# A change to a kernel

A Trainium2 kernel in Tile for eight cores. Each change is traced through the code before it is run; then its result is given, and at the end why.

## The inputs

From the reference program:

~~~python
D_MODEL = 1024
BATCH = 1
SEQ = 512
DEPTH = 1
N_META = 16
CHUNK = 64
N_PAD = CHUNK - N_META
GLA_HEADS = 4
GLA_DK = 128
GLA_DV = 256
GLA_KEY = GLA_HEADS * GLA_DK
GLA_VAL = GLA_HEADS * GLA_DV
GATE_RANK = 16
GATE_TAU = 16.0
SSM_WIDTH = D_MODEL
SSM_GROUP = 16
SSM_GROUPS = SSM_WIDTH // SSM_GROUP
SSM_STATE = 64
D_FF = 4 * D_MODEL
EPS = 1e-6
Q_END = GLA_KEY
K_END = Q_END + GLA_KEY
V_END = K_END + GLA_VAL
R_END = V_END + GLA_VAL
A_END = R_END + GATE_RANK
U_END = A_END + SSM_WIDTH
G1_END = U_END + D_MODEL
IN_WIDTH = G1_END + D_MODEL
kernel_name = "hybrid_gla_s5_gated_block"
~~~

The reference program's inputs, by name, type and shape, before any split over the cores:

~~~text
x: bfloat16 [1, 512, 1024]
meta_tokens: bfloat16 [16, 1024]
g_mix_pre: bfloat16 [1, 1024]
w_in: bfloat16 [1, 1024, 6160]
w_gate_up: bfloat16 [1, 16, 512]
b_gate: bfloat16 [1, 512]
gla_norm_g: bfloat16 [1, 4, 256]
w_o_gla: bfloat16 [1, 1024, 1024]
a_re: bfloat16 [1, 64, 64]
a_im: bfloat16 [1, 64, 64]
log_step: bfloat16 [1, 64]
b_re: bfloat16 [1, 64, 64, 16]
b_im: bfloat16 [1, 64, 64, 16]
c_re: bfloat16 [1, 64, 16, 64]
c_im: bfloat16 [1, 64, 16, 64]
d_skip: bfloat16 [1, 1024]
w_glu: bfloat16 [1, 1024, 2048]
b_glu: bfloat16 [1, 2048]
w_out: bfloat16 [1, 1024, 1024]
g_mix_post: bfloat16 [1, 1024]
g_ffn_pre: bfloat16 [1, 1024]
w_ff1: bfloat16 [1, 1024, 4096]
w_ff2: bfloat16 [1, 4096, 1024]
g_ffn_post: bfloat16 [1, 1024]
~~~

## The kernel

This version passes the check below. Parts that the changes do not touch are left out, as marked.

~~~python
import math
import concourse.bass as bass
from concourse import mybir
from concourse.libnrt import PhysicalAddress, get_dma_mask_from_physical, logical_to_physical_core_id
P = 128
GROUPS = [list(range(8))]
ALL = ("core_a", "core_b", "hbm")
PAIR = ("core_a", "core_b")
def input_shard_spec():
    return {
        "x": (None, ALL, None),
        "w_gate_up": (None, None, PAIR),
        "b_gate": (None, PAIR),
        "gla_norm_g": (None, PAIR, "hbm"),
        "a_re": (None, ALL, None),
        "a_im": (None, ALL, None),
        "log_step": (None, ALL),
        "b_re": (None, ALL, None, None),
        "b_im": (None, ALL, None, None),
        "c_re": (None, ALL, None, None),
        "c_im": (None, ALL, None, None),
        "d_skip": (None, ALL),
# ... lines 23 to 25 left out
def kernel(tc, ins, outs):
    nc = tc.nc
    bf = mybir.dt.bfloat16
    f32 = mybir.dt.float32
    u16 = mybir.dt.uint16
    A = mybir.AluOpType
    AF = mybir.ActivationFunctionType
    X = mybir.AxisListType.X
    out = outs[0]
    V, S, G, T, SP = nc.vector, nc.scalar, nc.gpsimd, nc.tensor, nc.sync
    EPS = 1e-6
    TWO_PI = 2.0 * math.pi * (1.0 - 2.0e-7)
    MAGIC = 12582912.0
    def pos(s):
        return 2 * s if s < 4 else 15 - 2 * s
    with tc.sbuf_pool(name="sb", bufs=1) as pool, tc.psum_pool(name="ps", bufs=8) as pp:
        cnt = [0]
        def sb(shape, dt, name, tag=None):
            return pool.tile(shape, dt, name=name, tag=tag or name)
        def ps(shape=(P, 512), dt=f32, name=None):
            cnt[0] += 1
            return pp.tile(list(shape), dt, name=name or f"ps{cnt[0]}", tag="bank")
# ... lines 48 to 50 left out
        def after(inst, dep, why):
            tc.add_manual_dep(inst.ins, dep.ins.name,
                              mybir.DependencyInfo(mybir.DependencyClass.Sync, mybir.DependencyReason.DATA), reason=why)
        xT = sb([P, 4, 8, 2, 64], bf, "xT")
        xTf = [xT[:, q].rearrange("p r k t -> p r (k t)") for q in range(4)]
        ga = sb([P, 8, 512], bf, "ga")
        orr = sb([P, 8, 2, 64], bf, "orr")
# ... lines 58 to 64 left out
        S.dma_start(out=xo[64:80], in_=ins["meta_tokens"][:, :])
# ... lines 66 to 71 left out
        S.dma_start(out=prm[8:16].rearrange("g (f n) -> g f n", f=2), in_=ins["a_im"][0].unsqueeze(1).broadcast_to([8, 2, 64]))
        S.dma_start(out=prm[0:8].rearrange("g (f n) -> g f n", f=2), in_=ins["a_re"][0].unsqueeze(1).broadcast_to([8, 2, 64]))
        S.dma_start(out=prm[16:24].rearrange("g (s h) -> g s h", s=8), in_=ins["d_skip"][0].rearrange("(g h) -> g h", h=16).unsqueeze(1).broadcast_to([8, 8, 16]))
        ident = sb([P, P], bf, "ident")
        V.memset(ident[:], 0.0)
        G.affine_select(out=ident[:], in_=ident[:], pattern=[[-1, P]], compare_op=A.not_equal, fill=1.0, base=0, channel_multiplier=1)
        ls = sb([P, 8], bf, "ls")
        G.dma_start(out=ls[:], in_=ins["log_step"][0:1, :].broadcast_to([P, 8]))
# ... lines 80 to 87 left out
        G.dma_start(out=bgr[:], in_=ins["b_gate"][0:1, :])
        G.dma_start(out=prm2[16:17], in_=ins["gla_norm_g"][0])
        idp = sb([P, 8, 16], bf, "idp")
        for s_ in range(8):
            G.tensor_copy(idp[:, s_, :], ident[:, 16 * pos(s_):16 * pos(s_) + 16])
        def wload(name, start, n):
            t = sb([P, 8, n], bf, name)
            return t, SP.dma_start(out=t[:], in_=ins["w_in"][0, :, bass.ds(start, n)].rearrange("(k p) n -> p k n", p=P))
# ... lines 96 to 116 left out
        V.memset(sg[64:128], 1.0)
        nsg = sb([P, 2], f32, "nsg")
        for hf in range(2):
            for i, c in enumerate((1.0, TWO_PI)):
                V.memset(nsg[64 * hf:64 * hf + 64, i:i + 1], c * (1 - 2 * hf))
        rst = sb([P, 528], bf, "rst")
        V.memset(rst[:], 1.0)
        V.memset(rst[:, 0:1], 0.0)
        V.memset(rst[:, 16:528].rearrange("p (c t) -> p c t", t=64)[:, :, 0:1], 0.0)
        maskf = sb([P, 64], f32, "maskf")
        V.memset(maskf[:], 1.0)
# ... lines 128 to 134 left out
        mask = sb([P, 4, 64], u16, "mask")
        sq = sb([80, 1024], bf, "sq")
        ssx = sb([80, 2], f32, "ssx")
        S.activation(sq[:, 0:512], xo[:, 0:512], AF.Square, accum_out=ssx[:, 0:1])
        V.scalar_tensor_tensor(out=sq[:, 512:1024], in0=xo[:, 512:1024], scalar=1.0 / 1024, in1=xo[:, 512:1024], op0=A.mult, op1=A.mult, accum_out=ssx[:, 1:2])
        V.tensor_scalar(ssx[:, 1:2], ssx[:, 1:2], EPS, None, op0=A.add)
        V.memset(bbpad[:], 0.0)
        S.activation(ssx[:, 0:1], ssx[:, 0:1], AF.Ln, scale=1.0 / 1024, bias=ssx[:, 1:2])
        S.activation(ssx[:, 0:1], ssx[:, 0:1], AF.Exp, scale=-0.5)
        xn = sb([80, 1024], bf, "xn", "sq")
        ppm = ps((P, 32), bf)
        T.transpose(ppm[:], prm[:], ident[0:32, 0:32])
        prt = sb([P, 32], f32, "prt")
        ar, ai, dd, gpre = prt[:, 0:8], prt[:, 8:16], prt[:, 16:24], prt[:, 24:32]
        V.tensor_copy(prt[:], ppm[:])
        pxr = ps((P, 8, 64), bf)
        for k in range(8):
            T.transpose(pxr[:, k, :], xo[0:64, k * P:(k + 1) * P], ident[0:64, 0:64])
        xrT = sb([P, 8, 64], bf, "xrT")
        pw = ps()
        pt = [ps((P, 2, 80), bf) for q in range(4)]
        xs_ = sb([P, 8, 64], bf, "xs_")
        xTm = sb([P, 8, 16], bf, "xTm")
        for hf in range(2):
            V.tensor_scalar(xn[:, 512 * hf:512 * hf + 512], xo[:, 512 * hf:512 * hf + 512], ssx[:, 0:1], None, op0=A.mult)
            for q in (2 * hf, 2 * hf + 1):
                for j in range(2):
                    k = 2 * q + j
                    T.transpose(pt[q][:, j, :], xn[:, k * P:(k + 1) * P], ident[0:80, 0:80])
        def proj(w, n0=0, n=P):
            a_ = ps((n, 512))
            for k in range(8):
                T.matmul(a_[:], lhsT=w[:, k, n0:n0 + n], rhs=xT[:, k // 2, :, k % 2, :], start=(k == 0), stop=(k == 7))
            return a_
        def projm(w, n=P):
            a_ = ps((n, 16))
            for k in range(8):
                T.matmul(a_[:], lhsT=w[:, k, 0:n], rhs=xTm[:, k, :], start=(k == 0), stop=(k == 7))
            return a_
        def gather(dst, src, i):
            ca.remote_dma_broadcast_einops(dst, src, remote_sem=ca.sems[i], repeat="R p f -> S p R f")
            ca.wait_inc(ca.sems[i], 16, acquire=[dst])
        def a2a(dst, src, i):
            ca.remote_dma_broadcast_einops(dst, src, remote_sem=ca.sems[i], rearrange="R p S f -> S p R f")
            ca.wait_inc(ca.sems[i], 16, acquire=[dst])
# ... lines 180 to 184 left out
        V.tensor_copy(wa[:, :, 1, :], wa[:, :, 0, :])
        V.tensor_copy(ipad[:, :, 112:128], ident[:].rearrange("p (g h) -> p g h", h=16))
        for hf, (n1, n2) in enumerate((("b_re", "b_im"), ("b_im", "b_re"))):
            r = slice(hf * 64, hf * 64 + 64)
# ... lines 189 to 192 left out
        wv, _ = wload("wv", pid * 128 + 1024, 128)
        wr, _ = wload("wr", pid * 128 + 2048, 128)
        SP.dma_start(out=prm2[0:8], in_=ins["g_mix_post"][0].rearrange("(k p) -> k p", p=P))
        SP.dma_start(out=prm2[8:16], in_=ins["g_ffn_pre"][0].rearrange("(k p) -> k p", p=P))
# ... lines 197 to 219 left out
        prev = []
        def run_loads(n, dep=None):
            for i in range(n):
                o_, i_ = big.pop(0)
                d = SP.dma_start(out=o_, in_=i_)
                if i == 0 and dep is not None:
                    after(d, dep, "exchange first")
                prev.append(d)
                if len(prev) > 2:
                    after(d, prev[-3], "pace weight loads")
        run_loads(4)
        ddg = sb([P, 8, P], bf, "ddg")
        G.tensor_tensor(out=ddg[:], in0=idp[:].rearrange("p t h -> p (t h)").unsqueeze(1).broadcast_to([P, 8, P]), in1=dd.unsqueeze(2).broadcast_to([P, 8, P]), op=A.mult)
        dt_ = sb([P, 8], f32, "dt_")
        S.activation(dt_[:], ls[:], AF.Exp)
        S.copy(xrT[:], pxr[:])
        x1 = sb([P, 8], f32, "adt")
        V.tensor_tensor(out=x1[:], in0=ar, in1=dt_[:], op=A.mult)
        th = sb([P, 8], f32, "th")
        V.scalar_tensor_tensor(out=th[:], in0=ai, scalar=1.0 / (2 * math.pi), in1=dt_[:], op0=A.mult, op1=A.mult)
        magx = sb([P, 8, 17], f32, "magx")
        V.tensor_tensor(out=magx[:], in0=idx[:, 0:17].unsqueeze(1).broadcast_to([P, 8, 17]),
                        in1=x1[:].unsqueeze(2).broadcast_to([P, 8, 17]), op=A.mult)
        S.activation(magx[:], magx[:], AF.Exp)
        S.preload_act_table_set("silu_and_others")
        def frac(dst, src, tmp):
            V.tensor_scalar(tmp, src, MAGIC, -MAGIC, op0=A.add, op1=A.add)
            V.tensor_tensor(out=dst, in0=src, in1=tmp, op=A.subtract)
        t8a = sb([P, 8], f32, "t8a")
        frac(th[:], th[:], t8a[:])
        ang = sb([P, 8, 17], f32, "ang")
        angt = sb([P, 8, 17], f32, "angt")
        th8 = sb([P, 8], f32, "th8")
        V.tensor_scalar(th8[:], th[:], 8.0, None, op0=A.mult)
        V.tensor_tensor(out=ang[:], in0=idx[:, 0:17].unsqueeze(1).broadcast_to([P, 8, 17]),
                        in1=th[:].unsqueeze(2).broadcast_to([P, 8, 17]), op=A.mult)
        V.tensor_scalar(t8a[:], th8[:], MAGIC, -MAGIC, op0=A.add, op1=A.add)
        V.tensor_scalar(angt[:], ang[:], MAGIC, -MAGIC, op0=A.add, op1=A.add)
        V.tensor_tensor(out=th8[:], in0=th8[:], in1=t8a[:], op=A.subtract)
        V.tensor_tensor(out=ang[:], in0=ang[:], in1=angt[:], op=A.subtract)
        V.scalar_tensor_tensor(out=angt[:], in0=ang[:], scalar=-1.0, in1=ang[:], op0=A.mult, op1=A.max)
        sin1 = sb([P, 8, 17], f32, "sin1")
        cos1 = sb([P, 8, 17], f32, "cos1")
        S.activation(sin1[:], ang[:], AF.Sin, scale=TWO_PI)
        S.activation(cos1[:], angt[:], AF.Sin, scale=-TWO_PI, bias=hpi[:])
        ang2 = sb([P, 8, 67], f32, "ang2")
        ang2t = sb([P, 8, 67], f32, "ang2t")
        G.tensor_tensor(out=ang2[:], in0=idx[:, 17:84].unsqueeze(1).broadcast_to([P, 8, 67]),
                        in1=th8[:].unsqueeze(2).broadcast_to([P, 8, 67]), op=A.mult)
        d0 = sb([P, 8, 66], f32, "d0")
        G.tensor_copy(d0[:], magx[:, :, 8:9].broadcast_to([P, 8, 66]))
        G.memset(d0[:, :, 0:1], 0.0)
        for q in range(4):
            V.tensor_tensor(out=xTm[:, 2 * q:2 * q + 2], in0=pt[q][:, :, 64:80], in1=gpre[:, 2 * q:2 * q + 2].unsqueeze(2).broadcast_to([P, 2, 16]), op=A.mult)
        sq2 = sb([P, 2, 8], f32, "sq2")
        ari = prt[:, 0:16].rearrange("p (a g) -> p a g", a=2)
        V.tensor_tensor(out=sq2[:], in0=ari, in1=ari, op=A.mult)
        den = sb([P, 8], f32, "den")
        V.tensor_tensor(out=den[:], in0=sq2[:, 0], in1=sq2[:, 1], op=A.add)
        V.reciprocal(den[:], den[:])
        V.tensor_scalar(ang2t[:], ang2[:], MAGIC, -MAGIC, op0=A.add, op1=A.add)
        V.tensor_tensor(out=ang2[:], in0=ang2[:], in1=ang2t[:], op=A.subtract)
        mq = sb([P, 2, 2, 8], f32, "mq")
        V.tensor_tensor(out=mq[:, 0], in0=ari, in1=den[:].unsqueeze(1).broadcast_to([P, 2, 8]), op=A.mult)
        V.tensor_scalar(mq[:, 1, 0], mq[:, 0, 1], sg[:], -1.0, op0=A.mult, op1=A.mult)
        V.tensor_scalar(mq[:, 1, 1], mq[:, 0, 0], sg[:], None, op0=A.mult)
        V.scalar_tensor_tensor(out=ang2t[:], in0=ang2[:], scalar=-1.0, in1=ang2[:], op0=A.mult, op1=A.max)
        sint = sb([P, 8, 67], f32, "sint")
        cost = sb([P, 8, 67], f32, "cost")
        S.activation(sint[:], ang2[:], AF.Sin, scale=nsg[:, 1:2])
        S.activation(cost[:], ang2t[:], AF.Sin, scale=-TWO_PI, bias=hpi[:])
        G.tensor_copy(cld[:, 1, 0, :], cld[:, 0, 1, :])
        G.tensor_copy(cld[:, 1, 1, :], cld[:, 0, 0, :])
        G.tensor_scalar(wgu[:], wgu[:], -0.5, None, op0=A.mult)
        G.tensor_scalar(bgr[:], bgr[:], -1.0, None, op0=A.mult)
        ppm2 = ps((P, 19), bf)
        pc = ps((P, 2, P), bf)
        for i in range(6):
            T.matmul(pw[:], lhsT=ones[:], rhs=rst[:, 0:512], start=True, stop=True)
        pal, pu, pk = ps(), ps(), ps()
        pmm = ps((P, 3, 16))
        def alow(dst, k, r):
            a = 32 * (k % 4)
            T.matmul(dst[a:a + 32], lhsT=wa[:, k].rearrange("p a b -> p (a b)"), rhs=r, start=(k < 4), stop=(k >= 4), skip_group_check=True)
        for q in range(4):
            for w, a_ in ((wu, pu), (wk, pk)):
                for k in (2 * q, 2 * q + 1):
                    T.matmul(a_[:], lhsT=w[:, k, :], rhs=xT[:, q, :, k % 2, :], start=(k == 0), stop=(k == 7))
            if q == 2:
                T.transpose(pc[:, 0, :], cld[:, 0].rearrange("p a b -> p (a b)"), ident[:])
                T.transpose(pc[:, 1, :], cld[:, 1].rearrange("p a b -> p (a b)"), ident[:])
            if q == 0:
                for i, w in ((1, wu), (2, wk)):
                    for k in range(8):
                        T.matmul(pmm[:, i], lhsT=w[:, k, :], rhs=xTm[:, k, :], start=(k == 0), stop=(k == 7))
        uall = sb([P, 528], bf, "uall")
        S.copy(uall[:, 0:16], pmm[:, 1])
        S.copy(uall[:, 16:528], pu[:])
        pr = sb([P, 8, 17], f32, "pr")
        pi = sb([P, 8, 17], f32, "pi")
        V.tensor_tensor(out=pr[:], in0=magx[:], in1=cos1[:], op=A.mult)
        V.tensor_tensor(out=pi[:], in0=magx[:], in1=sin1[:], op=A.mult)
        prb_ = sb([P, 8, 17], bf, "prb_")
        pis = sb([P, 8, 17], bf, "pis")
        V.tensor_copy(prb_[:], pr[:])
        V.tensor_scalar(pis[:], pi[:], sg[:], None, op0=A.mult)
        prx = sb([P, 8, 8, 16], bf, "prx")
        pix = sb([P, 8, 8, 16], bf, "pix")
        S.copy(prx[:], prb_[:, :, 9:17].unsqueeze(3).broadcast_to([P, 8, 8, 16]))
        G.tensor_copy(pix[:], pis[:, :, 9:17].unsqueeze(3).broadcast_to([P, 8, 8, 16]))
        for k in range(8):
            alow(pmm[:, 0], k, xTm[:, k, :])
        for k in range(8):
            alow(pal, k, xT[:, k // 2, :, k % 2, :])
        al = sb([P, 528], bf, "al")
        km = sb([P, 16], bf, "km")
        S.copy(al[:, 0:16], pmm[:, 0])
        S.copy(al[:, 16:528], pal[:])
        S.copy(km[:], pmm[:, 2])
        u2 = sb([P, 8, 66], bf, "u2")
        pu2 = [ps((P, 2, 66)) for i in range(4)]
        for g2 in range(2):
            for s_ in range(8):
                o_ = 112 - 16 * pos(s_)
                for i in range(4):
                    r_ = slice(32 * i, 32 * i + 32)
                    T.matmul(pu2[i][:, g2, :], lhsT=ipad[r_, 2 * i + g2, o_:o_ + P], rhs=uall[r_, s_::8], start=(s_ == 0), stop=(s_ == 7))
        pg, pgm = ps(), ps((P, 16))
        T.matmul(pgm[:], lhsT=bgr[:], rhs=ones[0:1, 0:16], start=True, stop=False)
        T.matmul(pgm[:], lhsT=wgu[:], rhs=al[:, 0:16], start=False, stop=True)
        T.matmul(pg[:], lhsT=bgr[:], rhs=ones[0:1, :].unsqueeze(1).broadcast_to([1, 4, P]), start=True, stop=False)
        T.matmul(pg[:], lhsT=wgu[:], rhs=al[:, 16:528], start=False, stop=True)
        T.transpose(ppm2[:], prm2[:], ident[0:19, 0:19])
        pvt = proj(wv)
        zz = sb([P, 2, 8], f32, "zz")
        V.tensor_scalar(zz[:, 0], pr[:, :, 1], -1.0, None, op0=A.add)
        V.tensor_copy(zz[:, 1], pi[:, :, 1])
        pib = sb([P, 8, 9], bf, "pib")
        prs = sb([P, 8, 9], bf, "prs")
        for i in range(4):
            S.copy(u2[:, 2 * i:2 * i + 2, :], pu2[i][:])
        lg = sb([P, 528], f32, "lg")
        S.activation(lg[:, 0:16], pgm[:], AF.Abs)
        S.activation(lg[:, 16:528], pg[:], AF.Abs)
        S.preload_act_table_set("natural_log_exp_and_others")
        G.tensor_copy(pib[:], pi[:, :, 0:9])
        V.tensor_scalar(prs[:], pr[:, :, 0:9], sg[:], -1.0, op0=A.mult, op1=A.mult)
        V.tensor_tensor(out=mq[:], in0=mq[:], in1=zz[:].unsqueeze(1).broadcast_to([P, 2, 2, 8]), op=A.mult)
        fri = sb([P, 2, 8], f32, "fri")
        V.tensor_tensor(out=fri[:], in0=mq[:, :, 0], in1=mq[:, :, 1], op=A.add)
        def b4a(t, n):
            return t.unsqueeze(3).broadcast_to([P, 8, n, 16])
        def b4b(t, n):
            return t.unsqueeze(2).broadcast_to([P, 8, n, 16])
        cst = sb([P, 2, 8, 16], bf, "cst")
        V.tensor_copy(cst[:].rearrange("p a g h -> p (a g h)"), pc[:].rearrange("p a b -> p (a b)"))
        w1 = sb([P, 8, 9, 16], bf, "w1")
        w2 = sb([P, 8, 9, 16], bf, "w2")
        ew = epad[:].rearrange("p g (t h) -> p g t h", h=16)
        G.tensor_tensor(out=w1[:], in0=b4a(prs[:], 9), in1=b4b(cst[:, 0], 9), op=A.mult)
        c2 = sb([P, 8, 8, 16], bf, "c2")
        w3 = sb([P, 8, 8, 16], bf, "w3")
        w4 = sb([P, 8, 8, 16], bf, "w4")
        G.tensor_tensor(out=w3[:], in0=b4a(pis[:, :, 1:9], 8), in1=b4b(cst[:, 0], 8), op=A.mult)
        G.tensor_tensor(out=w4[:], in0=b4a(prb_[:, :, 1:9], 8), in1=b4b(cst[:, 1], 8), op=A.mult)
        mn = sb([P, 528], f32, "mn")
        S.activation(lg[:], lg[:], AF.Exp, scale=-1.0)
        S.activation(lg[:], lg[:], AF.Ln, bias=onesf[:])
        bbst = sb([P, 8, 16], bf, "bbst")
        bbsw = sb([P, 8, 16], bf, "bbsw")
        t16 = sb([P, 2, 2, 8, 16], f32, "t16")
        V.tensor_tensor(out=t16[:, 0], in0=bb2[:], in1=fri[:, 0].unsqueeze(1).unsqueeze(3).broadcast_to([P, 2, 8, 16]), op=A.mult)
        V.tensor_tensor(out=t16[:, 1], in0=bb2[:], in1=fri[:, 1].unsqueeze(1).unsqueeze(3).broadcast_to([P, 2, 8, 16]), op=A.mult)
        V.tensor_tensor(out=bbst[:], in0=t16[:, 0, 0], in1=t16[:, 1, 1], op=A.add)
        V.tensor_tensor(out=bbsw[:], in0=t16[:, 0, 1], in1=t16[:, 1, 0], op=A.subtract)
        bl = sb([P, 8, 8, 16], bf, "bl")
        w5 = sb([P, 8, 8, 16], bf, "w5")
        w6 = sb([P, 8, 8, 16], bf, "w6")
        V.tensor_tensor(out=w5[:], in0=prx[:], in1=b4b(bbst[:], 8), op=A.mult)
        V.tensor_tensor(out=w6[:], in0=pix[:], in1=b4b(bbsw[:], 8), op=A.mult)
        V.tensor_tensor(out=bl[:], in0=w5[:], in1=w6[:], op=A.add)
        V.tensor_copy(bbpad[:, :, 16:32], bbst[:])
        prt2 = sb([P, 19], f32, "prt2")
        V.tensor_copy(prt2[:], ppm2[:])
        gpost, gfpre, gn = prt2[:, 0:8], prt2[:, 8:16], prt2[:, 16:17]
        bga, bgb = prt2[:, 17:18], prt2[:, 18:19]
        nbg = sb([P, 1], f32, "nbg")
        V.tensor_scalar(nbg[:], bgb, -1.0, None, op0=A.mult)
        gnh = sb([P, 1], f32, "gnh")
        V.tensor_scalar(gnh[:], gn, 0.5, None, op0=A.mult)
        V.tensor_tensor(out=w2[:], in0=b4a(pib[:], 9), in1=b4b(cst[:, 1], 9), op=A.mult)
        vT = sb([P, 512], bf, "vT", "sq")
        S.copy(vT[:], pvt[:])
        pb = ps((P, 8, P), bf)
        for g in range(8):
            T.transpose(pb[:, g, :], bl[:, g].rearrange("p s h -> p (s h)"), ident[:])
        bm = sb([P, 8, P], bf, "bm")
        S.copy(bm[:], pb[:])
        prr = proj(wr)
        V.scalar_tensor_tensor(out=mn[:, 0:16], in0=pgm[:], scalar=0.0, in1=lg[:, 0:16], op0=A.max, op1=A.add)
        V.scalar_tensor_tensor(out=mn[:, 16:528], in0=pg[:], scalar=0.0, in1=lg[:, 16:528], op0=A.max, op1=A.add)
        bc = sb([P, 528], f32, "bc")
        V.tensor_tensor_scan(out=bc[:], data0=rst[:], data1=mn[:], initial=0.0, op0=A.mult, op1=A.add)
        bcm = bc[:, 16:528].rearrange("p (c t) -> p c t", t=64)
        df = sb([P, 528], f32, "df")
        V.tensor_tensor(out=df[:, 0:16], in0=bc[:, 0:16], in1=bc[:, 15:16].broadcast_to([P, 16]), op=A.subtract)
        V.tensor_tensor(out=df[:, 16:528].rearrange("p (c t) -> p c t", t=64), in0=bcm, in1=bcm[:, :, 32:33].broadcast_to([P, 8, 64]), op=A.subtract)
        G.tensor_tensor(out=ew, in0=w1[:], in1=w2[:], op=A.subtract)
        cs = sb([P, 9], f32, "cs")
        cst_ = sb([P, 8], f32, "cst_")
        G.tensor_tensor(out=cst_[:], in0=bcm[:, :, 63], in1=bcm[:, :, 32], op=A.subtract)
        G.tensor_tensor(out=cs[:, 0:7], in0=cst_[:, 0:7], in1=bcm[:, 1:8, 32], op=A.add)
        G.tensor_copy(cs[:, 7:8], bcm[:, 0, 32:33])
        G.tensor_tensor(out=c2[:], in0=w3[:], in1=w4[:], op=A.subtract)
        cosb = sb([P, 8, 64], bf, "cosb")
        sinb = sb([P, 8, 64], bf, "sinb")
        S.copy(cosb[:], cost[:, :, 1:65])
        S.activation(sinb[:], sint[:, :, 1:65], AF.Copy, scale=nsg[:, 0:1])
        pvpm = ps((16, P))
        for k in range(8):
            T.matmul(pvpm[:], lhsT=xTm[:, k, :], rhs=wv[:, k, :], start=(k == 0), stop=(k == 7))
        pvp = ps((P, 4, P), bf)
        for m in range(4):
            T.transpose(pvp[:, m, :], vT[:, m * P:(m + 1) * P], ident[:])
        vvm = sb([16, P], bf, "vvm")
        S.copy(vvm[:], pvpm[:])
        vv = sb([P, 4, P], bf, "vv")
        S.copy(vv[:], pvp[:])
        pvl = []
        for gh in range(2):
            pv = ps((P, 4, 66))
            pvs = ps((P, 4, 66))
            for g in range(4 * gh, 4 * gh + 4):
                T.matmul(pv[:, g % 4, :], lhsT=bm[:, g, :], rhs=u2[:, g, :], start=True, stop=True)
            for g in range(4 * gh, 4 * gh + 4):
                for hf in range(2):
                    T.matmul(pvs[64 * hf:64 * hf + 64, g % 4, :], lhsT=bm[:, g, 64 - 64 * hf:128 - 64 * hf], rhs=u2[:, g, :], start=True, stop=True)
            pvl.append((pv, pvs))
        rot = sb([P, 8, 66], bf, "rot")
        rt = sb([P, 8, 66], bf, "rt")
        for gh in range(2):
            g4 = slice(4 * gh, 4 * gh + 4)
            V.tensor_tensor(out=rot[:, g4], in0=pvl[gh][0][:], in1=cost[:, g4, 0:66], op=A.mult)
            V.tensor_tensor(out=rt[:, g4], in0=pvl[gh][1][:], in1=sint[:, g4, 0:66], op=A.mult)
        ek = sb([P, 528], f32, "ek")
        eq = sb([P, 512], f32, "eq", "k0")
        S.activation(ek[:], df[:], AF.Exp, scale=1.0 / 16)
        S.activation(eq[:], df[:, 16:528], AF.Exp, scale=-1.0 / 16)
        S.activation(cs[:, 0:8], cs[:, 0:8], AF.Exp, scale=-1.0 / 16)
        tm = sb([P, 8, P], bf, "tm")
        def tmat(gh):
            ptt = ps((P, 4, P))
            T.matmul(ptt[:].rearrange("p a b -> p (a b)"), lhsT=ident[:], rhs=ddg[:, 4 * gh:4 * gh + 4, :].rearrange("p a b -> p (a b)"), start=True, stop=False, skip_group_check=True)
            for g in range(4 * gh, 4 * gh + 4):
                for b, order in ((0, (0, 1, 2, 3)), (1, (3, 2, 1, 0))):
                    for a in order:
                        s_ = 7 - a if b else a
                        T.matmul(ptt[32 * a:32 * a + 32, g % 4, 16 * s_:], lhsT=bbpad[:, g, 16 - 16 * b:48 - 16 * b], rhs=epad[:, g, 0:P - 16 * s_],
                                 start=False, stop=(g % 4 == 3 and b == 1), skip_group_check=True)
            S.copy(tm[:, 4 * gh:4 * gh + 4, :], ptt[:])
        tmat(0)
        tmat(1)
        S.preload_act_table_set("gelu_apprx_tanh_and_others")
        pq = proj(wq)
        kTm = sb([P, 16], bf, "kTm")
        kT = sb([P, 512], bf, "kT")
        qT = sb([P, 512], bf, "qT")
        V.tensor_tensor(out=rot[:], in0=rot[:], in1=rt[:], op=A.add)
        ww = sb([P, 8, 66], bf, "ww")
        V.tensor_tensor_scan(out=ww[:].rearrange("p g c -> p (g c)"), data0=d0[:].rearrange("p g c -> p (g c)"),
                             data1=rot[:].rearrange("p g c -> p (g c)"), initial=0.0, op0=A.mult, op1=A.add)
        wc = sb([P, 8, 64], bf, "wc")
        wsn = sb([P, 8, 64], bf, "wsn")
        V.tensor_tensor(out=wc[:], in0=ww[:, :, 1:65], in1=cosb[:], op=A.mult)
        V.tensor_tensor(out=wsn[:], in0=ww[:, :, 1:65], in1=sinb[:], op=A.mult)
        V.tensor_tensor(out=kTm[:], in0=km[:], in1=ek[:, 0:16], op=A.mult)
        V.tensor_tensor(out=kT[:], in0=pk[:], in1=ek[:, 16:528], op=A.mult)
        V.scalar_tensor_tensor(out=qT[:], in0=pq[:], scalar=128.0 ** -0.5, in1=eq[:], op0=A.mult, op1=A.mult)
        for hf in range(2):
            G.affine_select(out=maskf[hf * 64:hf * 64 + 64], in_=maskf[hf * 64:hf * 64 + 64], pattern=[[1, 64]],
                            compare_op=A.is_ge, fill=0.0, base=0, channel_multiplier=-1)
        G.memset(sel[:], 0.0)
        G.tensor_copy(mask[:], maskf[:].unsqueeze(1).broadcast_to([P, 4, 64]))
        py = ps((P, 4, P))
        for g in range(8):
            o_ = py[(g // 4) * 64:(g // 4) * 64 + 64, g % 4, :]
            T.matmul(o_, lhsT=u2[:, g, 2:66], rhs=tm[:, g, :], start=True, stop=False)
            T.matmul(o_, lhsT=wc[:, g, :], rhs=epad[:, g, 16:144], start=False, stop=False)
            T.matmul(o_, lhsT=wsn[:, g, :], rhs=c2[:, g].rearrange("p t h -> p (t h)"), start=False, stop=True)
        yg = sb([P, 8, 4, 16], bf, "yg")
        S.activation(yg[:].rearrange("p t g h -> p g t h"), py[:].rearrange("p g (t h) -> p g t h", h=16), AF.Gelu_apprx_tanh)
        pkt = ps((P, 5, P), bf)
        for m in range(4):
            T.transpose(pkt[:, m, :], kT[:, m * P:(m + 1) * P], ident[:])
        T.transpose(pkt[0:16, 4, :], kTm[:], ident[:])
        kt = sb([P, 4, P], bf, "kt", "wk")
        ktm = sb([16, P], bf, "ktm")
# ... lines 517 to 519 left out
        for k in range(0, 1):
            T.matmul(pzg[:], lhsT=wzg[:, k, :], rhs=xT[:, k // 2, :, k % 2, :], start=(k == 0), stop=(k == 7))
        pyt = ps((P, 8, 64))
        for t in range(8):
            for g2 in range(2):
                h_ = slice(g2 * 64, g2 * 64 + 64)
                T.matmul(pyt[h_, t, :], lhsT=yg[h_, t].rearrange("p g h -> p (g h)"), rhs=ident[h_, h_], start=True, stop=True)
        gs = sb([P, 512], bf, "gs")
        evg = V.tensor_copy(gs[:].rearrange("p (c t) -> p t c", t=8), pyt[:])
        gather(ga[:], gs[:], 1)
        run_loads(2, evg)
        sil = sb([P, 512], f32, "sil", "k1")
        stb = sb([P, 8, P], bf, "stb", "ang2")
        ps0 = ps((P, P))
        T.matmul(ps0[:], lhsT=ktm[:], rhs=vvm[:], start=True, stop=True)
# ... lines 535 to 549 left out
        for k in range(1, 8):
            T.matmul(pzg[:], lhsT=wzg[:, k, :], rhs=xT[:, k // 2, :, k % 2, :], start=(k == 0), stop=(k == 7))
        S.activation(stb[:, 0, :], ps0[:], AF.Copy, scale=cs[:, 7:8])
        S.activation(sil[:], prr[:], AF.Tanh, scale=0.5)
        csr = cs[:, 0:8].rearrange("p (c two) -> p two c", two=2)
        for par in range(2):
# ... lines 556 to 558 left out
        for c in range(7):
            V.scalar_tensor_tensor(out=stb[:, c + 1, :], in0=stb[:, c, :], scalar=cs[:, c:c + 1], in1=stt[:, c, :], op0=A.mult, op1=A.add)
        V.scalar_tensor_tensor(out=sil[:], in0=sil[:], scalar=1.0, in1=prr[:], op0=A.add, op1=A.mult)
        tzg = sb([P, 512], f32, "tzg", "k2")
        zs_ = sb([P, 512], bf, "zs_")
        S.activation(tzg[:], pzg[:], AF.Tanh, scale=0.5)
        S.preload_act_table_set("natural_log_exp_and_others")
        V.tensor_scalar(zs_[:], tzg[:], 1.0, None, op0=A.add)
        a2a(zr_[:], zs_[:].rearrange("p (s t) -> p s t", t=64), 3)
        tb = sb([P, 512], f32, "tb", "k0")
        tzs = sb([P, 512], f32, "tzs", "mn")
        gph = sb([P, 8, 64], f32, "gph", "ang2t")
        V.tensor_scalar(gph[:], gpost.unsqueeze(2).broadcast_to([P, 8, 64]), 0.5, None, op0=A.mult)
        pzs = proj(wzs)
        hv = [slice(0, 256), slice(256, 512)]
        for h_ in hv:
            S.activation(tzs[:, h_], pzs[:, h_], AF.Exp, scale=-1.0)
        po = [ps((P, 4, 64)) for i in range(2)]
        for m in range(4):
# ... lines 578 to 592 left out
        for hf in (1, 0):
            c4 = slice(4 * hf, 4 * hf + 4)
            V.scalar_tensor_tensor(out=om[:, c4, 0, :], in0=sil[:, hf * 256:hf * 256 + 256].rearrange("p (s t) -> p s t", t=64), scalar=gnh[:],
                                   in1=po[hf][:], op0=A.mult, op1=A.mult)
        evo = S.copy(om[:, :, 1, :], pss[:].rearrange("p (s t) -> p s t", t=64))
        for h_ in hv:
            S.activation(tzs[:, h_], tzs[:, h_], AF.Ln, bias=onesf[:])
# ... lines 600 to 604 left out
        for h_ in hv:
            S.activation(tb[:, h_], pB[:, h_], AF.Exp, scale=-1.0, bias=nbg[:])
            S.activation(tb[:, h_], tb[:, h_], AF.Ln, bias=onesf[:])
        so = sb([P, 4, 64], f32, "so")
        V.tensor_tensor(out=so[:], in0=orr[:, 0::2, 1, :], in1=orr[:, 1::2, 1, :], op=A.add)
        S.activation(so[:], so[:], AF.Ln, scale=1.0 / 256, bias=epst[:])
        for h_ in hv:
            V.tensor_tensor(out=tb[:, h_], in0=tzs[:, h_], in1=tb[:, h_], op=A.add)
        ys = sb([P, 512], bf, "ys")
        ro = sb([P, 4, 64], bf, "ro")
        S.activation(ro[:], so[:], AF.Exp, scale=-0.5)
        for h_ in hv:
            S.activation(tb[:, h_], tb[:, h_], AF.Exp, scale=-1.0, bias=ln2[:])
        on = sb([P, 4, 2, 64], bf, "on", "w4")
        V.tensor_tensor(out=on[:], in0=orr[:, :, 0, :].rearrange("p (h w) t -> p h w t", w=2),
                        in1=ro[:].unsqueeze(2).broadcast_to([P, 4, 2, 64]), op=A.mult)
        for h_ in hv:
            evy = V.scalar_tensor_tensor(out=ys[:, h_], in0=pA[:, h_], scalar=bga, in1=tb[:, h_], op0=A.add, op1=A.mult)
        a2a(yr[:], ys[:].rearrange("p (s t) -> p s t", t=64), 4)
        run_loads(3, evy)
        c_a.__exit__(None, None, None)
        pw1 = ps()
        for i in range(3):
            T.matmul(pw1[:], lhsT=ident[:], rhs=wo[:, 0, 0:512], start=True, stop=True)
        m1 = sb([P, 8, 64], f32, "m1", "lg")
        mx = sb([P, 8, 64], bf, "mx", "w3")
        for hf in range(2):
            pY = ps((P, 4, 64))
# ... lines 633 to 637 left out
            V.tensor_tensor(out=m1[:, j4], in0=zr_[:, j4], in1=pY[:], op=A.mult)
            V.tensor_tensor(out=mx[:, j4], in0=m1[:, j4], in1=yr[:, j4], op=A.add)
        identf = sb([P, P], f32, "identf")
        V.tensor_copy(identf[:], ident[:])
        j16 = sb([P, 16], f32, "j16")
        V.tensor_reduce(out=j16[:], in_=identf[:].rearrange("p (r j) -> p j r", j=16), axis=X, op=A.add)
        for q in range(4):
            V.tensor_copy(sel[:, q, q::4], j16[:])
        t32 = sb([P, 32], f32, "t32")
        V.tensor_reduce(out=t32[:], in_=identf[:].rearrange("p (t q) -> p t q", q=4), axis=X, op=A.add)
        pairm = sb([P, 32, 4], f32, "pairm")
        V.tensor_copy(pairm[:], t32[:].unsqueeze(2).broadcast_to([P, 32, 4]))
        ha4 = sb([P, 4, 8, 2, 64], bf, "ha4", "xT")
        ha = [ha4[:, i] for i in range(4)]
        haf = [t.rearrange("p r j t -> p r (j t)") for t in ha]
        rp = [sb([P, 1024], bf, f"rp{m}", t) for m, t in enumerate(("wglu0", "wglu1", "wr"))]
        rp3 = [sb([P, 512], bf, f"rp3{i}", t) for i, t in enumerate(("wv", "wzs"))]
        wof = wo[:].rearrange("p k n -> p (k n)")
# ... lines 656 to 660 left out
        for k4 in range(2):
            for j in range(8):
                for k in range(4 * k4, 4 * k4 + 4):
                    T.matmul(pM[j // 4][:, j % 4, :], lhsT=wout[:, k, j * P:(j + 1) * P], rhs=mx[:, k, :], start=(k == 0 and j % 4 == 0), stop=(k == 7), skip_group_check=True)
        sqt = sb([P, 8, 64], bf, "sqt", "w1")
        pMg = sb([P, 8, 64], f32, "pMg", "df")
        pS = ps((P, 64))
        for hf in range(2):
# ... lines 669 to 675 left out
        rsm = sb([P, 64], f32, "rsm")
        S.activation(rsm[:], pS[:], AF.Ln, scale=0.25 / 1024, bias=epst[:])
        S.activation(rsm[:], rsm[:], AF.Exp, scale=-0.5)
        for k in range(4, 8):
            S.activation(wf1[:, k, :], wf1[:, k, :], AF.Copy, scale=gfpre[:, k:k + 1])
        hT = sb([P, 8, 64], bf, "hT", "w2")
        for q in range(4):
            j2 = slice(2 * q, 2 * q + 2)
            V.tensor_tensor(out=pMg[:, j2], in0=pMg[:, j2], in1=rsm[:].unsqueeze(1).broadcast_to([P, 2, 64]), op=A.mult)
            evh = V.tensor_tensor(out=hT[:, j2], in0=pMg[:, j2], in1=xrT[:, j2], op=A.add)
            cb.remote_dma_broadcast_einops(haf[q], hT[:, j2].rearrange("p j t -> p (j t)"), remote_sem=cb.sems[q], repeat="R p f -> S p R f")
        for q in range(4):
# ... lines 688 to 695 left out
        pH = [ps((64, 512)) for i in range(2)]
        def own(q):
            for j in (2 * q, 2 * q + 1):
                T.matmul(pH[j // 4][:, (j % 4) * P:(j % 4 + 1) * P], lhsT=hT[:, j, :], rhs=ident[:], start=True, stop=True)
        for q, n in ((0, 2), (1, 1), (2, 1)):
            for i in range(n):
                T.matmul(pw2[:], lhsT=ident[:], rhs=wf1[:, 0, :], start=True, stop=True)
            own(q)
        act = sb([P, 4, 4, 8, 16], bf, "act")
        rl = [sb([P, 512], bf, f"rl{i}", f"k{i + 1}") for i in range(2)]
        pfs = [ps() for f in range(4)]
        def ff1(f, q):
            for j in range(2):
                T.matmul(pfs[f][:], lhsT=wf1[:, 2 * q + j, f * P:(f + 1) * P], rhs=ha[q][:, :, j, :], start=(q == 0 and j == 0), stop=(q == 3 and j == 1))
# ... lines 710 to 712 left out
        hnat = sb([64, 1024], bf, "hnat", "w6")
        S.copy(hnat[:, 0:512], pH[0][:])
        V.tensor_copy(hnat[:, 512:1024], pH[1][:])
        hscr = nc.dram_tensor("hscr", [64, 1024], bf, kind="Internal")
        SP.dma_start(out=hscr[:, :], in_=hnat[:])
        hrow = [sb([n, 256], bf, f"hrow{i}", t) for i, (n, t) in enumerate(zip(parts, ("ek", "bc", "eq_")))]
        for i in range(3):
            t0 = (0, 32, 48)[i]
# ... lines 721 to 740 left out
        of = [sb([n, 256], f32, f"of{i}", t) for i, (n, t) in enumerate(zip(parts, ("rot", "rt", "d0")))]
        ob = [sb([n, 256], bf, f"ob{i}", t) for i, (n, t) in enumerate(zip(parts, ("cosb", "sinb", "gs")))]
        rsf = [sb([n, 2], f32, f"rsf{i}") for i, n in enumerate(parts)]
        r2 = sb([P, 3, 3], f32, "r2")
        def ff2(m):
            cols = ((0, 512), (512, 256), (768, 256)) if m == 3 else ((0, 512), (512, 512))
            acc = [ps((P, dn)) for d0_, dn in cols]
            def mm(i, f):
                d0_, dn = cols[i]
                T.matmul(acc[i][:], lhsT=act[:, f, m].rearrange("p s j -> p (s j)"), rhs=wf2[f // 2][:, f % 2, d0_:d0_ + dn], start=(f == 0), stop=(f == 3))
# ... lines 751 to 770 left out
            else:
                finish(0)
                cb.wait_inc(cb.sems[7], 16, acquire=[rp3[0][:]])
                cb.wait_inc(cb.sems[11], 16, acquire=[rp3[1][:]])
        def total(i):
            n = parts[i]
            pF[i] = ps((n, 256))
            ms = ((0, 1), (2,), (3,))[i]
            for q in range(4):
                for a, m in enumerate(ms):
                    T.matmul(pF[i][64 * a:64 * a + 64], lhsT=sel[:, q, :], rhs=rp[m][:, q * 256:(q + 1) * 256] if m < 3 else rp3[q // 2][:, q % 2 * 256:q % 2 * 256 + 256],
                             start=(q == 0), stop=(q == 3), skip_group_check=True)
            S.activation(sqo[i][:], pF[i][:], AF.Square, accum_out=rsf[i][:, 1:2])
            V.tensor_tensor(out=of[i][:], in0=pF[i][:], in1=gfpost[0:n], op=A.mult)
        def scale(i):
            n = parts[i]
            pSS = ps((n, 1))
            T.matmul(pSS[:], lhsT=pair[0:n, 0:n], rhs=rsf[i][:, 1:2], start=True, stop=True)
            S.activation(rsf[i][:, 0:1], pSS[:], AF.Ln, scale=r2[0:n, 1, i:i + 1], bias=epst[0:n])
            S.activation(rsf[i][:, 0:1], rsf[i][:, 0:1], AF.Exp, scale=-0.5, bias=r2[0:n, 2, i:i + 1])
        def finish(i):
            V.scalar_tensor_tensor(out=ob[i][:], in0=of[i][:], scalar=rsf[i][:, 0:1], in1=hrow[i][:], op0=A.mult, op1=A.add)
        ff2(0)
# ... lines 794 to 799 left out
        V.scalar_tensor_tensor(out=r2[:, 1], in0=r2[:, 0], scalar=1.0 / 1024, in1=r2[:, 0], op0=A.mult, op1=A.mult)
# ... lines 801 to 808 left out
        for arm in tc.SwitchCoreId([mybir.EngineType.Pool, mybir.EngineType.SP, mybir.EngineType.Activation]):
# ... lines 810 to 816 left out
            else:
                n = 0
                for r in range(1, 8):
                    src = logical_to_physical_core_id(arm.logical + r, arm.node_id_4)
                    n += bin(get_dma_mask_from_physical(src, dst)).count("1")
                def rows(i):
                    t0 = (0, 32, 48)[i] * 1024
                    return of_[:, t0:t0 + parts[i] * 256].rearrange("r (p f) -> p r f", f=256)
# ... lines 825 to 834 left out
~~~

## The check

Each version is built for the chip and then run in the instruction-level simulator with its race detector on. The run must end, and the outputs must be finite and agree with the reference within bounds. A version can fail by a data race, a semaphore race, a deadlock, NaN or inf, wrong values, a read of memory that it has not written, or a refusal by the build. The simulator fills memory that was never written with NaN and refuses most reads of bytes that still belong to an earlier tile. Tile gives a tile its slot at its first write; tiles of one tag take their slots in the order in which the code first writes them, while other ready work may be reordered; a deadlock over slots is found when the kernel is built.

## Change 1, to the kernel above

~~~diff
--- before.py
+++ after.py
@@ -279,11 +279,11 @@
         V.reciprocal(den[:], den[:])
         V.tensor_scalar(ang2t[:], ang2[:], MAGIC, -MAGIC, op0=A.add, op1=A.add)
         V.tensor_tensor(out=ang2[:], in0=ang2[:], in1=ang2t[:], op=A.subtract)
+        V.scalar_tensor_tensor(out=ang2t[:], in0=ang2[:], scalar=-1.0, in1=ang2[:], op0=A.mult, op1=A.max)
         mq = sb([P, 2, 2, 8], f32, "mq")
         V.tensor_tensor(out=mq[:, 0], in0=ari, in1=den[:].unsqueeze(1).broadcast_to([P, 2, 8]), op=A.mult)
         V.tensor_scalar(mq[:, 1, 0], mq[:, 0, 1], sg[:], -1.0, op0=A.mult, op1=A.mult)
         V.tensor_scalar(mq[:, 1, 1], mq[:, 0, 0], sg[:], None, op0=A.mult)
-        V.scalar_tensor_tensor(out=ang2t[:], in0=ang2[:], scalar=-1.0, in1=ang2[:], op0=A.mult, op1=A.max)
         sint = sb([P, 8, 67], f32, "sint")
         cost = sb([P, 8, 67], f32, "cost")
         S.activation(sint[:], ang2[:], AF.Sin, scale=nsg[:, 1:2])
@@ -312,6 +312,8 @@
                 for i, w in ((1, wu), (2, wk)):
                     for k in range(8):
                         T.matmul(pmm[:, i], lhsT=w[:, k, :], rhs=xTm[:, k, :], start=(k == 0), stop=(k == 7))
+                for k in range(8):
+                    alow(pmm[:, 0], k, xTm[:, k, :])
         uall = sb([P, 528], bf, "uall")
         S.copy(uall[:, 0:16], pmm[:, 1])
         S.copy(uall[:, 16:528], pu[:])
@@ -327,8 +329,6 @@
         pix = sb([P, 8, 8, 16], bf, "pix")
         S.copy(prx[:], prb_[:, :, 9:17].unsqueeze(3).broadcast_to([P, 8, 8, 16]))
         G.tensor_copy(pix[:], pis[:, :, 9:17].unsqueeze(3).broadcast_to([P, 8, 8, 16]))
-        for k in range(8):
-            alow(pmm[:, 0], k, xTm[:, k, :])
         for k in range(8):
             alow(pal, k, xT[:, k // 2, :, k % 2, :])
         al = sb([P, 528], bf, "al")
@@ -377,11 +377,11 @@
         w2 = sb([P, 8, 9, 16], bf, "w2")
         ew = epad[:].rearrange("p g (t h) -> p g t h", h=16)
         G.tensor_tensor(out=w1[:], in0=b4a(prs[:], 9), in1=b4b(cst[:, 0], 9), op=A.mult)
+        G.tensor_tensor(out=ew, in0=w1[:], in1=w2[:], op=A.subtract)
         c2 = sb([P, 8, 8, 16], bf, "c2")
         w3 = sb([P, 8, 8, 16], bf, "w3")
         w4 = sb([P, 8, 8, 16], bf, "w4")
         G.tensor_tensor(out=w3[:], in0=b4a(pis[:, :, 1:9], 8), in1=b4b(cst[:, 0], 8), op=A.mult)
-        G.tensor_tensor(out=w4[:], in0=b4a(prb_[:, :, 1:9], 8), in1=b4b(cst[:, 1], 8), op=A.mult)
         mn = sb([P, 528], f32, "mn")
         S.activation(lg[:], lg[:], AF.Exp, scale=-1.0)
         S.activation(lg[:], lg[:], AF.Ln, bias=onesf[:])
@@ -395,10 +395,33 @@
         bl = sb([P, 8, 8, 16], bf, "bl")
         w5 = sb([P, 8, 8, 16], bf, "w5")
         w6 = sb([P, 8, 8, 16], bf, "w6")
+        V.tensor_tensor(out=w2[:], in0=b4a(pib[:], 9), in1=b4b(cst[:, 1], 9), op=A.mult)
         V.tensor_tensor(out=w5[:], in0=prx[:], in1=b4b(bbst[:], 8), op=A.mult)
         V.tensor_tensor(out=w6[:], in0=pix[:], in1=b4b(bbsw[:], 8), op=A.mult)
         V.tensor_tensor(out=bl[:], in0=w5[:], in1=w6[:], op=A.add)
         V.tensor_copy(bbpad[:, :, 16:32], bbst[:])
+        vT = sb([P, 512], bf, "vT", "sq")
+        S.copy(vT[:], pvt[:])
+        prr = ps()
+        def rmm(k):
+            T.matmul(prr[:], lhsT=wr[:, k, :], rhs=xT[:, k // 2, :, k % 2, :], start=(k == 0), stop=(k == 7))
+        for k in range(4):
+            rmm(k)
+        pb = ps((P, 8, P), bf)
+        for g in range(8):
+            T.transpose(pb[:, g, :], bl[:, g].rearrange("p s h -> p (s h)"), ident[:])
+        bm = sb([P, 8, P], bf, "bm")
+        S.copy(bm[:], pb[:])
+        for k in range(4, 8):
+            rmm(k)
+        V.scalar_tensor_tensor(out=mn[:, 0:16], in0=pgm[:], scalar=0.0, in1=lg[:, 0:16], op0=A.max, op1=A.add)
+        V.scalar_tensor_tensor(out=mn[:, 16:528], in0=pg[:], scalar=0.0, in1=lg[:, 16:528], op0=A.max, op1=A.add)
+        bc = sb([P, 528], f32, "bc")
+        V.tensor_tensor_scan(out=bc[:], data0=rst[:], data1=mn[:], initial=0.0, op0=A.mult, op1=A.add)
+        bcm = bc[:, 16:528].rearrange("p (c t) -> p c t", t=64)
+        df = sb([P, 528], f32, "df")
+        V.tensor_tensor(out=df[:, 0:16], in0=bc[:, 0:16], in1=bc[:, 15:16].broadcast_to([P, 16]), op=A.subtract)
+        V.tensor_tensor(out=df[:, 16:528].rearrange("p (c t) -> p c t", t=64), in0=bcm, in1=bcm[:, :, 32:33].broadcast_to([P, 8, 64]), op=A.subtract)
         prt2 = sb([P, 19], f32, "prt2")
         V.tensor_copy(prt2[:], ppm2[:])
         gpost, gfpre, gn = prt2[:, 0:8], prt2[:, 8:16], prt2[:, 16:17]
@@ -407,34 +430,15 @@
         V.tensor_scalar(nbg[:], bgb, -1.0, None, op0=A.mult)
         gnh = sb([P, 1], f32, "gnh")
         V.tensor_scalar(gnh[:], gn, 0.5, None, op0=A.mult)
-        V.tensor_tensor(out=w2[:], in0=b4a(pib[:], 9), in1=b4b(cst[:, 1], 9), op=A.mult)
-        vT = sb([P, 512], bf, "vT", "sq")
-        S.copy(vT[:], pvt[:])
-        pb = ps((P, 8, P), bf)
-        for g in range(8):
-            T.transpose(pb[:, g, :], bl[:, g].rearrange("p s h -> p (s h)"), ident[:])
-        bm = sb([P, 8, P], bf, "bm")
-        S.copy(bm[:], pb[:])
-        prr = proj(wr)
-        V.scalar_tensor_tensor(out=mn[:, 0:16], in0=pgm[:], scalar=0.0, in1=lg[:, 0:16], op0=A.max, op1=A.add)
-        V.scalar_tensor_tensor(out=mn[:, 16:528], in0=pg[:], scalar=0.0, in1=lg[:, 16:528], op0=A.max, op1=A.add)
-        bc = sb([P, 528], f32, "bc")
-        V.tensor_tensor_scan(out=bc[:], data0=rst[:], data1=mn[:], initial=0.0, op0=A.mult, op1=A.add)
-        bcm = bc[:, 16:528].rearrange("p (c t) -> p c t", t=64)
-        df = sb([P, 528], f32, "df")
-        V.tensor_tensor(out=df[:, 0:16], in0=bc[:, 0:16], in1=bc[:, 15:16].broadcast_to([P, 16]), op=A.subtract)
-        V.tensor_tensor(out=df[:, 16:528].rearrange("p (c t) -> p c t", t=64), in0=bcm, in1=bcm[:, :, 32:33].broadcast_to([P, 8, 64]), op=A.subtract)
-        G.tensor_tensor(out=ew, in0=w1[:], in1=w2[:], op=A.subtract)
         cs = sb([P, 9], f32, "cs")
         cst_ = sb([P, 8], f32, "cst_")
         G.tensor_tensor(out=cst_[:], in0=bcm[:, :, 63], in1=bcm[:, :, 32], op=A.subtract)
         G.tensor_tensor(out=cs[:, 0:7], in0=cst_[:, 0:7], in1=bcm[:, 1:8, 32], op=A.add)
         G.tensor_copy(cs[:, 7:8], bcm[:, 0, 32:33])
+        G.tensor_tensor(out=w4[:], in0=b4a(prb_[:, :, 1:9], 8), in1=b4b(cst[:, 1], 8), op=A.mult)
         G.tensor_tensor(out=c2[:], in0=w3[:], in1=w4[:], op=A.subtract)
         cosb = sb([P, 8, 64], bf, "cosb")
         sinb = sb([P, 8, 64], bf, "sinb")
-        S.copy(cosb[:], cost[:, :, 1:65])
-        S.activation(sinb[:], sint[:, :, 1:65], AF.Copy, scale=nsg[:, 0:1])
         pvpm = ps((16, P))
         for k in range(8):
             T.matmul(pvpm[:], lhsT=xTm[:, k, :], rhs=wv[:, k, :], start=(k == 0), stop=(k == 7))
@@ -466,6 +470,8 @@
         S.activation(ek[:], df[:], AF.Exp, scale=1.0 / 16)
         S.activation(eq[:], df[:, 16:528], AF.Exp, scale=-1.0 / 16)
         S.activation(cs[:, 0:8], cs[:, 0:8], AF.Exp, scale=-1.0 / 16)
+        S.copy(cosb[:], cost[:, :, 1:65])
+        S.activation(sinb[:], sint[:, :, 1:65], AF.Copy, scale=nsg[:, 0:1])
         tm = sb([P, 8, P], bf, "tm")
         def tmat(gh):
             ptt = ps((P, 4, P))
~~~

### Trace

1. Hunks, in the diff's order:
- `ang2t` (the abs via max) moves above the `mq` lines. VectorE only.
- `alow(pmm[:, 0], k, xTm[:, k, :])` moves into the `q == 0` branch. TensorE, one bank.
- `G.tensor_tensor(out=ew, in0=w1[:], in1=w2[:])` moves up to just after `w1`; the `w4` product moves down to just before `c2`.
- The `w2` product moves above `w5`. `vT`, `pb`, `bm`, `mn`, `bc`, `df` move above `prt2`. `proj(wr)` becomes `rmm`, split 4 + 4 around the `pb` transposes.
- `cosb` and `sinb` on ScalarE move below the `cs` exponential.

2. `ang2t`: its old value is last read by `V.tensor_tensor(out=ang2[:], in0=ang2[:], in1=ang2t[:], ...)`, which still precedes the overwrite. The `mq` lines touch only `ari`, `den`, `sg` and `mq`. The only later reader is the `cost` Sin, still below. Order kept.

3. `alow` on `pmm`. Could its start flags spoil the groups in columns 1 and 2? Both `pmm[:, i]` groups run k = 0..7 and finish before `alow` begins. For k = 0, a = 0 with start true; k = 3, a = 96 with start true; k = 4, a = 0 with start false; k = 7, a = 96 with stop. The Trainium skill's PSUM page says `first_mm` clears bits over the bank in the written quadrants, never data, so finished columns 1 and 2 keep their values. Each quadrant is started once, then added to once, with matmuls in program order. `wa[:, :, 1, :]` is filled by `V.tensor_copy(wa[:, :, 1, :], wa[:, :, 0, :])` well above, and `xTm` by the loop over `pt`. The sums are unchanged.

4. `prr` before `pb`: can the 8 bufs of tag `bank` run out? By then `pk`, `pg`, `pgm`, `pc`, `ppm2`, `pvt` may be live; `prr` and `pb` make 8. `pc` frees at the `cst` copy and `pvt` at the `vT` copy, both above. The pair `prr`, `pb` must now be live together, since the `pb` transposes stand between the two halves of `rmm`; before, `pb` was last read above `proj(wr)`. `pb` waits for `bl`, whose inputs `w5` and `w6` need `prx`, `pix`, `bbst`, `bbsw`, none of which depends on `prr`. The moved `mn` reads `pgm`, `pg` and `lg`, all produced earlier. No cycle appears here.

5. `rmm`: k = 0 starts, k = 3 is the last of the first half, k = 4 resumes without start, k = 7 stops. The transposes between write `pb`, a different live tile and so a different bank. The accumulation survives.

6. `ew`. The new order reads: `w2 = sb([P, 8, 9, 16], bf, "w2")`, then the `w1` product, then `G.tensor_tensor(out=ew, in0=w1[:], in1=w2[:], op=A.subtract)`. Who wrote `w2` before this? The tile is created two lines above the `w1` product. Its sole producer, `V.tensor_tensor(out=w2[:], in0=b4a(pib[:], 9), ...)`, stands after `bbsw`, later in the code. Dependencies follow code order, so the subtract has no producer of `w2` to wait for; the later write can only be held behind this read. The 8 × 9 × 16 × 2 = 2304 bytes per partition of `w2` are thus read with nothing written in them. Tile gives a slot at the first write, so the tile does not even own its bytes yet.

7. Does a later line redo `ew`? The old line after `df` is deleted and the printed code has no second write of `ew`. `tmat` and the `py` matmuls consume `epad[:, g, ...]`, so the bad value is used.

8. `w4` and `c2`: `w4` is written on GpSimd directly before `c2` reads it. The skill's GPSIMD page warns that consecutive Pool instructions are no barrier between cores, but Tile makes the `c2` subtract wait for the `w4` product that it reads. `cst` and `prb_` are still live. Sound.

9. `cosb`, `sinb`: first read in `wc` and `wsn`, below the new place. `cost` and `sint` are not overwritten between in the printed lines. Copy is a filler function in every set, so the active table does not matter. Sound.

10. Weighing: the one fault is the `ew` subtract reading `w2` ahead of its only write, on every schedule. The expected form is a refused read of unwritten or unowned memory; NaN downstream or a build complaint over the unslotted tile are weaker alternatives. Forecast: the run fails at that read.

Verdict before the run: it reads memory that it has not written, or goes out of bounds (chance of passing: 3 in 100).

### Result

The version read memory that it had not written, or went out of bounds.

~~~text
concourse.bass_interp.WorkerFailure: Worker process crashed during simulation: 1 (exit code 1), 2 (exit code 1), 3 (exit code 1), 4 (exit code 1), 5 (exit code 1), 6 (exit code 1), 7 (exit code 1), 8 (exit code 1)
Worker 1 raised RuntimeError: Attempt to read data for sbuf tensor w2_523 (id: 95) accessed memory that's uninitialized
(The other workers' errors are in this exception's `raised`, and on stderr.)
~~~

## Trying a fix

Step 6 of the trace already found this fault. The message's `w2_523` is the tile `w2`, uninitialized when the moved `ew` subtract reads it. A repair has to put that subtract after the `w2` product; just before `cs`, its old neighbourhood, also keeps GpSimd's queue order.

~~~diff
--- before.py
+++ after.py
@@ -378,5 +378,4 @@
         ew = epad[:].rearrange("p g (t h) -> p g t h", h=16)
         G.tensor_tensor(out=w1[:], in0=b4a(prs[:], 9), in1=b4b(cst[:, 0], 9), op=A.mult)
-        G.tensor_tensor(out=ew, in0=w1[:], in1=w2[:], op=A.subtract)
         c2 = sb([P, 8, 8, 16], bf, "c2")
         w3 = sb([P, 8, 8, 16], bf, "w3")
@@ -431,4 +430,5 @@
         gnh = sb([P, 1], f32, "gnh")
         V.tensor_scalar(gnh[:], gn, 0.5, None, op0=A.mult)
+        G.tensor_tensor(out=ew, in0=w1[:], in1=w2[:], op=A.subtract)
         cs = sb([P, 9], f32, "cs")
         cst_ = sb([P, 8], f32, "cst_")
~~~

With the subtract below the `w2` product, both its inputs have producers earlier in the code, and `tmat` and the `py` matmuls still read `epad` afterwards. No tile, tag or PSUM bank is added. The remaining risk lies in the parts the first fault hid: `w4` written after `df`, the split `rmm` around `pb`, and the `alow` group moved within `pmm`. Their order traces as sound, so a pass is likely. Chance of passing: 88 in 100.

The patched version passed the check.

The pass confirms that the subtract's place was the fault; the patched version was not run on a chip. The patch cures it by restoring the true dependency, and silences nothing. It gives up the change's early place for the `ew` subtract, which could also stand directly after the `w2` product; the rest of the change stays. The other hunks passed together; no run tested one alone. The patch does not keep all of GpSimd's old code order, as the try says: the `w4` product stood before the subtract in the first kernel and stands after it now, which is harmless, since neither reads the other's output.

## Why change 1 failed

The deciding rule is that the bytes of a tile that an elementwise line such as this subtract reads must be written by a line above it in the code, since Tile builds its dependencies from the accesses in that order. The diff shows the subtract above the only write of `w2`, and the message confirms that `w2` was uninitialized when read. Before the change the subtract stood after `df`, below the product that it reads, and so waited for it.

A chip would be harmed too: by the code, `ew` is a view of `epad`, which the `tmat` and `py` matmuls read, so stale bytes would enter the result (not run).

The trace in hindsight. Step 6 decided it, and its 2304 bytes recount correctly.

Step 8 holds: Tile makes the `c2` subtract wait for the `w3` and `w4` products that stand above it; `w3`, `w4` and `c2` all start at partition 0, so each core also reads only partitions it wrote itself.

The result settles the doubt in step 10 between a refused read, NaN and a build complaint: the program was built and the read was refused. The bank count in step 4 assumed which tiles were live; the patched version keeps the split `rmm` and the early `pb`, so no slot deadlock arose there.

To carry over. When a change moves an instruction earlier in a Tile kernel, check for each of its operands that the producing line still stands above it, above all when the same change moves that producer too.
